# A change to a kernel

A Trainium2 kernel in raw Bass. Each change is traced through the code before it is run; then its result is given, and at the end why.

## The inputs

From the reference program:

~~~python
D_MODEL = 1024
BATCH = 1
SEQ = 256
DEPTH = 2
HEAD_DIM = 64
A_HEADS = 4
IDX_HEADS = 8
IDX_DIM = 64
DSA_TOPK_MAX = 256
DSA_IDX_SCALE = (IDX_HEADS ** -0.5) * (IDX_DIM ** -0.5)
B_HEADS = 4
MOBA_BLOCK = 256
MOBA_TOPK = 3
MOBA_Q_CHUNK = 64
C_HEADS = 8
Q_BLOCK = 128
D_FF = 2816
ROPE_THETA = 10000.0
RMS_EPS = 1e-6
A_WIDTH = A_HEADS * HEAD_DIM
B_WIDTH = B_HEADS * HEAD_DIM
C_WIDTH = C_HEADS * HEAD_DIM
MIX_WIDTH = A_WIDTH + B_WIDTH + C_WIDTH
IN_SIZES = (A_WIDTH, HEAD_DIM, HEAD_DIM, IDX_HEADS * IDX_DIM, IDX_DIM, IDX_HEADS,
            B_WIDTH, B_WIDTH, B_WIDTH,
            C_WIDTH, C_WIDTH, C_WIDTH, C_HEADS, C_WIDTH)
IN_WIDTH = sum(IN_SIZES)
POOL_WIDTH = 512
POOL_WINDOWS = (2, 4, 8, 16)
POOL_GROUPS = len(POOL_WINDOWS)
POOL_GROUP_DIM = POOL_WIDTH // POOL_GROUPS
GLA_HEADS = 4
GLA_DK = 64
GLA_DV = 128
GLA_KEY_WIDTH = GLA_HEADS * GLA_DK
GLA_VAL_WIDTH = GLA_HEADS * GLA_DV
GLA_GATE_RANK = 16
GLA_GATE_TAU = 16.0
GLA_CHUNK = 64
MLA_HEADS = 8
def setup_inputs(seed=0):
    out = dict(first_inputs(seed))
    for name, value in second_inputs(seed + 1).items():
        if name != "x":
            out[name + "_2"] = value
    return out
def setup_inputs(seed=0):
    import zlib
    import numpy as np
    out = dict(_drawn_inputs(seed))
    spreads = {}
    factors = {'a_q_norm': 3.562,
     'a_k_norm': 3.149,
     'b_q_norm': 3.802,
     'b_k_norm': 4.117,
     'c_q_norm': 3.568,
     'c_k_norm': 3.326,
     'norm_post_mix_2': 2.733,
     'norm_post_ffn_2': 3.663,
     'pool_scale_2': 3.296,
     'gla_norm_2': 5.078,
     'mla_q_norm_2': 8.0,
     'mla_kv_norm_2': 8.0}
    for name, (base, spread) in spreads.items():
        noise = np.random.default_rng([zlib.crc32(name.encode()), seed]).standard_normal(out[name].shape)
        drawn = base * np.exp(spread * noise) if base else spread * noise
        out[name] = __import__('jax').numpy.asarray(drawn.astype(out[name].dtype))
    for name, factor in factors.items():
        out[name] = (out[name] * factor).astype(out[name].dtype)
    return out
~~~

## The kernel

This version passes the check below. Parts that the changes do not touch are left out, as marked.

~~~python
from contextlib import ExitStack
import math
import numpy as np
import concourse.bass as bass
from concourse import mybir
F32 = mybir.dt.float32
F32R = mybir.dt.float32r
BF16 = mybir.dt.bfloat16
I32 = mybir.dt.int32
U32 = mybir.dt.uint32
ALU = mybir.AluOpType
ACT = mybir.ActivationFunctionType
AX_X = mybir.AxisListType.X
# ... lines 14 to 25 left out
MIX1 = (("I_Q", 384, 512), ("A_Q", 0, 256), ("A_K", 256, 64), ("A_V", 320, 64), ("I_K", 896, 64),
# ... lines 27 to 29 left out
I_Q, A_Q, A_K, A_V, I_K, I_W, C_F, C_Q, C_K, C_V, B_Q, B_K, C_G, B_V = (
# ... lines 31 to 155 left out
def build(nc, w, out):
    with ExitStack() as ctx:
# ... lines 158 to 186 left out
        ps = ctx.enter_context(nc.psum_tensor("ps", [P, 8, 512], F32))
# ... lines 188 to 217 left out
        S = {n: sem(n) for n in (
            "post_mean", "post_root", "turn_done", "thi_ready", "tlo_ready", "rows_ready", "gmean", "groot",
            "proj_ready", "normed", "rope_ready", "cqk_ready", "qkT_done", "qkT_ready",
            "idx_done", "relu_ready", "idx_used", "mask_ready", "absz_ready", "ln_ready", "logf_ready",
            "cum_done", "aug_ready", "scores_done", "max_ready", "exp_ready", "pT_done", "pT_ready", "o_done",
# ... lines 223 to 241 left out
        def piece_lo(dve, i, q):
# ... lines 243 to 245 left out
            nc.vector.tensor_tensor(w_lo[:, i, a:a + n], raw[:, i, a:a + n], w_hi[:, i, a:a + n].bitcast(F32),
                                    ALU.subtract).then_inc(low_ready if last else first_lo, 1)
# ... lines 248 to 254 left out
        def split_lo(dve, i):
            if i >= NP_:
                return
            dve.wait_ge(high_ready, i + 1)
            s, n = i % RING, n_of(i)
            nc.vector.tensor_tensor(w_lo[:, s, 0:n], raw[:, s, 0:n], w_hi[:, s, 0:n].bitcast(F32),
                                    ALU.subtract).then_inc(low_ready, 1)
# ... lines 262 to 302 left out
        proj = region(0, (TT, IN1))
# ... lines 304 to 306 left out
        log_f = region(10656, (TT, P))
# ... lines 308 to 310 left out
        forget_rest = proj[:, 0, I_Q:I_Q + SEQ]
# ... lines 312 to 332 left out
        z_f, z_abs, z_ln = (stat[:, 80 + 16 * i:96 + 16 * i].rearrange("p (t n) -> p t n", t=TT) for i in range(3))
# ... lines 334 to 345 left out
        def score_all(n):
            return ps[:, 0:2, :].rearrange("p b (c n) -> p b c n", c=2)[:, :, :, 0:n]
        def row_block(bl, t):
# ... lines 349 to 355 left out
            return proj[:, t, c0:c0 + P]
        def batches1():
            out_ = []
            def head(qb, kb, hd, qt, nk, shared):
                r = slice(64 * (hd % 2), 64 * (hd % 2) + 64)
                return (qkT[r, qb + hd // 2, qt * P:(qt + 1) * P], qkT[r, kb + (0 if shared else hd // 2), 0:nk])
            for name, qb, kb, vc, h0, gate, shared in (("c", 12, 16, C_V, 0, True, False), ("c", 12, 16, C_V, 4, True, False),
                                                       ("a", 0, 2, A_V, 0, False, True), ("b", 8, 10, B_V, 0, False, False)):
                for qt in range(TT):
                    nk = (qt + 1) * P
                    mix0 = {"a": 0, "b": 256, "c": 512}[name] + 64 * h0
                    out_.append(dict(
                        kind=name, qt=qt, nk=nk, scale=1.0, p=p1, pT=pT1,
                        main=[head(qb, kb, h0 + i, qt, nk, shared) for i in range(4)],
                        aug=[(head_rows[:, h0 + i:h0 + i + 1].to_broadcast([P, P]), forget[:, 0:nk]) for i in range(4)] if gate else None,
                        v=[[proj[:, kt, vc + (0 if shared else 64 * (h0 + i)):vc + (0 if shared else 64 * (h0 + i)) + 64]
# ... lines 372 to 374 left out
        def batches2():
            out_ = []
            for h0 in (0, 4):
                for qt in range(TT):
                    nk = (qt + 1) * P
                    out_.append(dict(
                        kind="m", qt=qt, nk=nk, scale=96 ** -0.5, p=p2, pT=pT2,
                        main=[(mla_qT[0:96, h0 + i, qt * P:(qt + 1) * P], mla_kT[0:96, h0 + i, 0:nk]) for i in range(4)],
# ... lines 383 to 425 left out
        def _(pe):
# ... lines 427 to 641 left out
            def batch_scores(b):
                for k in range(4):
                    q, key = b["main"][k]
                    nc.tensor.matmul(score_bank(k, b["nk"]), q, key, start=k < 2, stop=False, skip_group_check=True)
                if b["aug"] is not None:
                    for k in range(4):
                        q, key = b["aug"][k]
                        nc.tensor.matmul(score_bank(k, b["nk"]), q, key, start=False, stop=False, skip_group_check=True)
                for k in range(4):
                    d = score_bank(k, b["nk"])
                    if b["kind"] == "a":
                        m = nc.tensor.matmul(d, neg_ident[:, :], unsel[:, b["qt"], 0:b["nk"]],
                                             start=False, stop=True, skip_group_check=True)
                    else:
                        m = nc.tensor.matmul(d[:, b["nk"] - P:b["nk"]], neg_ident[:, :], later_bf[:, :], start=False,
# ... lines 657 to 677 left out
            def mixer1(s, i0):
# ... lines 679 to 690 left out
                def index_scores(*units):
                    qt = IDX_UNITS[units[0]][0]
                    nk = (qt + 1) * P
# ... lines 694 to 696 left out
                    for x in range(2):
                        for u in units:
                            hd = IDX_UNITS[u][1][x]
                            r = slice(64 * (hd % 2), 64 * (hd % 2) + 64)
                            mm = nc.tensor.matmul(ps[:, IDX_BANK[u], x * SEQ:x * SEQ + nk], qkT[r, 3 + hd // 2, qt * P:(qt + 1) * P],
                                                  qkT[r, 7, 0:nk], start=x == 0, stop=True, skip_group_check=True)
# ... lines 703 to 725 left out
                def after_part(m):
# ... lines 727 to 729 left out
                    if m == 5:
                        pe.wait_ge(S["qkT_ready"], 3)
                        index_scores(0, 1)
                        pe.wait_ge(S["logf_ready"], 1)
                        upto_all = const[:, CONST_AT["upto"][0]:CONST_AT["upto"][0] + SEQ]
                        nc.tensor.matmul(ps[:, 1, 0:SEQ], log_f[:, 0, :], upto_all, start=True, stop=False, skip_group_check=True)
                        nc.tensor.matmul(ps[:, 1, P:SEQ], log_f[:, 1, :], cst("upto"), start=False, stop=True,
# ... lines 737 to 787 left out
            def mixer2(s, l, i0):
# ... lines 789 to 804 left out
                def gla_sums():
                    pe.wait_ge(S["logf_ready"], 1)
# ... lines 807 to 997 left out
        def _(act):
            due = Due()
            def next_x(s, c, wait=True):
                if wait:
                    act.wait_ge(h_ready, due("h_ready"))
                nc.scalar.activation(x_hi(c), h[:, c, :], ACT.Copy, scale=gains[:, s, c:c + 1]).then_inc(xhi_ready, 1)
            def square(src, c):
                nc.scalar.activation(squares[:, c, :], src, ACT.Square).then_inc(sq_ready, 1)
            def post_gain(s, c, src):
                nc.scalar.activation(gained[:, c, :], src, ACT.Copy, scale=gains[:, POST_GAIN[s], c:c + 1]).then_inc(gained_ready, 1)
            def turned_hi(mdue, n, gain, dst, o=0, bank=0, singly=False):
                for c in range(n):
                    if c % 2 == 0:
                        act.wait_ge(S["turn_done"], mdue("turn_done"))
                    m = nc.scalar.activation(dst[:, o + c, 0, :], ps[:, bank + (c if singly else c // 2), (c % 2) * SEQ:(c % 2 + 1) * SEQ], ACT.Copy,
                                             scale=gain[:, c:c + 1])
# ... lines 1014 to 1024 left out
            def ffn(s, i0, post_norm):
                due("root_ready")
                for p in range(2 * STEPS):
# ... lines 1028 to 1034 left out
                        act.wait_ge(scaled_ready, due("scaled_ready"))
                        nc.scalar.activation(g_tmp, g_tmp, ACT.Silu).then_inc(silu_ready, 1)
                    else:
                        act.wait_ge(hid_ready, due("hid_ready"))
                        nc.scalar.copy(hid_hl[:, p - 1:p + 1, 0, :], u_tmp.rearrange("p (f n) -> p f n", f=2)).then_inc(hidhi_ready, 1)
                    if s == 0 and p == 2:
                        act.dma_start(pos_i[:, :], w["pos"]).then_inc(pos_in, 16)
                        act.dma_start(const[:, SETUP_W:], w["const"][:, SETUP_W:]).then_inc(tables_in, 16)
                        act.dma_start(small1[:, :, :], w["small1"]).then_inc(small1_in, 16)
                        act.dma_start(small2[:, :], w["small2"][0]).then_inc(small2_in, 16)
                    if s == 0 and p == 6:
                        act.wait_ge(const_in, 16)
                        nc.scalar.activation(neg_ident[:, :], ident, ACT.Copy, scale=NEG).then_inc(setup_done, 1)
                        nc.scalar.copy(later_bf[:, :], cst("later")).then_inc(setup_done, 1)
                        act.wait_ge(tables_in, 16)
                        nc.scalar.copy(head_rows[:, :], cst("head_rows")).then_inc(setup_done, 1)
                    if s == LAST and p in (7, 10, 13, 16):
                        n = (p - 7) // 3
                        act.wait_ge(hrows_done, n + 1)
                        nc.scalar.copy(h_rows[:, n // 2, 512 * (n % 2):512 * (n % 2) + 512], ps[:, 7, :]).then_inc(hrows_ready, 1)
                    if s == 0 and p == 2 * STEPS - 2:
                        act.wait_ge(ang_set, 1)
                        for x in range(2):
                            nc.scalar.activation(rope2[:, x], rope2_ang[:, x], ACT.Sin).then_inc(sin_set, 1)
                if s == LAST:
                    for x in range(2 * len(DOWN_ROWS) - 3):
                        split_hi(act, i0 + 2 * STEPS + x + 3)
                        if x == len(DOWN_ROWS) - 1:
                            for t in range(TT):
                                row_square(0, t)
                    for t in range(TT):
                        act.wait_ge(token_done, t + 1)
                        row_square(1, t)
                    return
                for q in range(KC // 2):
                    split_hi(act, i0 + 2 * STEPS + 3 * q + 3)
                    split_hi(act, i0 + 2 * STEPS + 3 * q + 4)
                    for c in (2 * q, 2 * q + 1):
                        if post_norm and q == KC // 2 - 1:
                            wait_chunk(act, s, c)
                            square(ps[:, down_bank(c), 0:SEQ], c)
                        elif post_norm:
                            act.wait_ge(h_ready, due("h_ready"))
                            square(gained[:, c, :], c)
                        else:
                            next_x(s + 1, c)
                            if c < KC - 2:
                                square(h[:, c, :], c)
                    if q < KC // 2 - 1:
                        split_hi(act, i0 + 2 * STEPS + 3 * q + 5)
                        if post_norm:
                            for c in (2 * q, 2 * q + 1):
                                post_gain(s, c, gained[:, c, :])
                if post_norm:
                    for c in (KC - 2, KC - 1):
                        post_gain(s, c, ps[:, down_bank(c), 0:SEQ])
                    due("root_ready")
                    split_hi(act, i0 + 2 * STEPS + 14)
                    after_post(s)
                else:
                    for c in (KC - 2, KC - 1):
                        square(h[:, c, :], c)
# ... lines 1097 to 1107 stand in the diff
                act.wait_ge(S["pT_done"], pT_before[i] + 2)
                nc.scalar.copy(batches[i]["pT"][:, 1, :], ps[:, 3, :]).then_inc(S["pT2_ready"], 1)
            def evacuate(i0, m):
                (g, last), (c0, n, _, _) = groups_of(WIN1)[m], WIN1[m]
                if not last:
                    return
                act.wait_ge(part_used, i0 + m + 1)
                if g == 0:
                    act.wait_ge(root_ready, due("root_ready"))
                for t in range(TT):
                    e = nc.scalar.activation(proj[:, t, c0:c0 + n], ps[:, 4 + 2 * (g % 2) + t, 0:n], ACT.Copy, scale=rstd[:, t:t + 1])
                e.then_inc(S["proj_ready"], 1)
            def mixer1(s, l, i0):
                mdue = Due()
                act.wait_ge(tables_in, 16)
                act.wait_ge(gains_scaled, 1)
                act.wait_ge(sets_clear, MIXERS_BEFORE[s])
                c_gain = small1[:, l, 392:394]
                def group_squares(c0, n, buf):
                    sq = buf[:, 0:2 * n].rearrange("p (t n) -> p t n", t=TT)
                    for t in range(TT):
                        nc.scalar.activation(sq[:, t, :], proj[:, t, c0:c0 + n], ACT.Square).then_inc(S["gsq_ready"], 1)
                def qk_copy(u):
                    blks, _, bank = QK_UNITS[u]
                    n = len(blks) * SEQ
                    act.wait_ge(S["qkT_done"], u + 1)
                    dst = qkT[:, blks[0]:blks[0] + len(blks), :].rearrange("p a b -> p (a b)")
                    if blks[0] >= 12:
                        x = blks[0] // 16
                        e = nc.scalar.activation(dst, ps[:, bank, 0:n], ACT.Copy, scale=c_gain[:, x:x + 1])
                    else:
                        e = nc.scalar.copy(dst, ps[:, bank, 0:n])
                    e.then_inc(S["qkT_ready"], 1)
                def relu(u):
                    qt, _ = IDX_UNITS[u]
                    act.wait_ge(S["idx_done"], u + 1)
                    if u >= 2:
                        act.wait_ge(S["idx_used"], u - 1)
                    nk = (qt + 1) * P
                    nc.scalar.activation(relu_r[:, u % 2, :, 0:nk], ps[:, IDX_BANK[u], :].rearrange("p (a n) -> p a n", a=2)[:, :, 0:nk],
                                         ACT.Relu).then_inc(S["relu_ready"], 1)
                def weights(i):
                    batch_weights(B1, i)
                def turned_p(i):
                    batch_turned(B1, i)
                def exponentials_next():
                    nc.scalar.activation(stat[:, 209:210], ones_col[:, 0:1], ACT.Exp)
                def forget_terms():
                    act.wait_ge(S["cum_done"], 1)
                    cum = ps[:, 1, 0:SEQ]
                    nc.scalar.copy(forget[:, :], cum).then_inc(S["aug_ready"], 1)
                def within_part(m):
                    if m == 4:
                        act.wait_ge(S["absz_ready"], 1)
                        nc.scalar.activation(z_ln, z_abs, ACT.Exp, scale=-1.0).then_inc(S["ln_ready"], 1)
                        act.wait_ge(S["ln_ready"], 1)
                        nc.scalar.activation(z_abs, z_ln, ACT.Ln, bias=1.0).then_inc(S["ln_ready"], 1)
                        exponentials_next()
                    if m == 5:
                        qk_copy(2)
                    if m == 7:
                        relu(4)
# ... lines 1170 to 1175 left out
                def after_part(m):
# ... lines 1177 to 1185 left out
                    if m in (3, 5, 7):
# ... lines 1187 to 1189 left out
                        group_squares(*{3: (A_Q, 320), 5: (C_Q, 512), 7: (C_K, 512)}[m], squares_early)
# ... lines 1191 to 1219 left out
                    if m == 13:
                        act.wait_ge(S["proj_ready"], 7)
                        for t in range(TT):
                            gate = proj[:, t, C_G:C_G + 512]
# ... lines 1224 to 1241 left out
            def mixer2(s, l, i0):
# ... lines 1243 to 1246 left out
                def evac(m, logits=ACT.Sigmoid):
# ... lines 1248 to 1251 left out
                    for a, b, func in ((0, G_R, ACT.Copy), (G_R, POOL_U, ACT.Silu), (POOL_U, GATES, ACT.Copy), (GATES, IN2, logits)):
# ... lines 1253 to 1255 left out
                        for t in range(TT):
                            dst = gates[:, t, a - GATES:b - GATES] if a >= GATES else proj2[:, t, a:b]
                            e = nc.scalar.activation(dst, ps[:, 4 + 2 * (g % 2) + t, a - c0:b - c0], func, scale=rstd[:, t:t + 1])
                    e.then_inc(S["proj_ready"], 1)
                def evac_queries(m):
# ... lines 1261 to 1263 left out
                    for t in range(TT):
                        e = nc.scalar.activation(qf[:, t, c0:c0 + n], ps[:, 4 + 2 * (g % 2) + t, 0:n], ACT.Copy, scale=group_rs[:, t:t + 1])
                    e.then_inc(S["proj_ready"], 1)
                def evac_keys(m):
# ... lines 1268 to 1271 left out
                    for t in range(TT):
                        heads_ = ps[:, 4 + 2 * (g % 2) + t, :].rearrange("p (c n) -> p c n", n=P)
                        nc.scalar.activation(k_full[:, t, :].rearrange("p (c n) -> p c n", n=96)[:, h0:h0 + 4, 0:64], heads_[:, :, 0:64],
                                             ACT.Copy, scale=group_rs[:, 2 + t:3 + t])
                        e = nc.scalar.activation(v2[:, t, :].rearrange("p (c n) -> p c n", n=64)[:, h0:h0 + 4, :], heads_[:, :, 64:128],
                                                 ACT.Copy, scale=group_rs[:, 2 + t:3 + t])
# ... lines 1278 to 1288 left out
                def within_part(m):
# ... lines 1290 to 1292 left out
                    if m == 9:
                        act.wait_ge(S["cums_done"], 1)
                        act.wait_ge(S["logf_ready"], 1)
                        nc.scalar.activation(e_up, ps[:, 0, :], ACT.Exp, scale=1 / 16).then_inc(S["exps_ready"], 1)
                        nc.scalar.activation(e_down, ps[:, 0, :], ACT.Exp, scale=-1 / 16).then_inc(S["exps_ready"], 1)
                        nc.scalar.activation(e_end, ps[:, 1, :], ACT.Exp, scale=1 / 16).then_inc(S["exps_ready"], 1)
                        nc.scalar.activation(decay.rearrange("p a b -> p (a b)"), ps[:, 2, 0:8], ACT.Exp, scale=1 / 16).then_inc(S["exps_ready"], 1)
# ... lines 1300 to 1312 left out
                def after_part(m):
# ... lines 1314 to 1342 left out
                    if m == 6:
                        act.wait_ge(S["absz_ready"], 1)
                        nc.scalar.activation(la_t[:, :, :], la_t[:, :, :], ACT.Exp, scale=-1.0).then_inc(S["ln_ready"], 1)
                        act.wait_ge(S["ln_ready"], 1)
                        nc.scalar.activation(la_t[:, :, :], la_t[:, :, :], ACT.Ln, bias=1.0).then_inc(S["ln_ready"], 1)
# ... lines 1348 to 1412 left out
        def _(dve):
            due = Due()
            chain = [0]
            def step(ins):
                chain[0] += 1
                ins.then_inc(dve_step, 1)
                dve.wait_ge(dve_step, chain[0])
# ... lines 1420 to 1422 left out
            def next_x_lo(s, c):
                dve.wait_ge(xhi_ready, due("xhi_ready"))
                nc.vector.scalar_tensor_tensor(x_lo(c), h[:, c, :], gains[:, s, c:c + 1], x_hi(c).bitcast(F32), ALU.mult,
                                               ALU.subtract).then_inc(xlo_ready, 1)
            def add_square(c, last=KC - 1):
# ... lines 1428 to 1433 left out
                else:
                    step(m)
            def token_roots(bank):
                dve.wait_ge(sum_done, due("sum_done"))
                step(nc.vector.tensor_scalar(eps_ms, ps[:, bank, 0:TT], EPS / D, EPS * EPS, ALU.mult, ALU.add))
                nc.vector.tensor_scalar(rstd, ps[:, bank, 0:TT], 1 / D, EPS, ALU.mult, ALU.add).then_inc(mean_ready, 1)
            def row_factor(bank):
                dve.wait_ge(bcast_done, due("bcast_done"))
                step(nc.vector.tensor_copy(row_b, ps[:, bank, SEQ:2 * SEQ]))
            def post_norm(s, bank, scaled, part, after, added=0):
                for c in range(added, KC - 1):
                    if c == 3:
                        split_lo(dve, part)
# ... lines 1447 to 1479 left out
                split_lo(dve, after)
                for c in range(KC):
                    dve.wait_ge(sq_ready, due("sq_ready"))
                for n in (4, 2):
                    step(nc.vector.tensor_tensor(squares[:, 0:n, :], squares[:, 0:n, :], squares[:, n:2 * n, :], ALU.add))
                nc.vector.tensor_tensor(acc, squares[:, 0, :], squares[:, 1, :], ALU.add).then_inc(acc_ready, 1)
            def turned_lo(mdue, n, gain, dst, o=0, bank=0, singly=False):
                for c in range(n):
                    if singly or c % 2 == 0:
                        dve.wait_ge(S["thi_ready"], mdue("thi_ready"))
                    m = nc.vector.scalar_tensor_tensor(dst[:, o + c, 1, :], ps[:, bank + (c if singly else c // 2), (c % 2) * SEQ:(c % 2 + 1) * SEQ],
                                                       gain[:, c:c + 1], dst[:, o + c, 0, :].bitcast(F32), ALU.mult, ALU.subtract)
                    if singly or c % 2 == 1 or c == n - 1:
                        m.then_inc(S["tlo_ready"], 1)
            def last_rows(i0):
# ... lines 1495 to 1497 left out
                for x in range(2 * len(DOWN_ROWS) - 3):
                    split_lo(dve, i0 + 2 * STEPS + x + 3)
                    if x == len(DOWN_ROWS) - 1:
                        dve.wait_ge(last_gain_in, 16)
                        for t in range(TT):
                            dve.wait_ge(outsq_ready, t + 1)
                            gain_rows(0, t)
                            step(nc.vector.scalar_tensor_tensor(eps_ms[:, t:t + 1], group_ss[:, t:t + 1], 1 / D, eps_ms[:, t:t + 1], ALU.mult, ALU.add))
                for t in range(TT):
# ... lines 1507 to 1509 left out
                    step(gain_rows(1, t))
# ... lines 1511 to 1515 left out
            def ffn(s, i0, post_norm_):
                def both(dst, p):
# ... lines 1518 to 1524 left out
                    return nc.vector.tensor_reduce(dst.rearrange("p (f n) -> p f n", f=2), ps[:, b:b + 2, :].rearrange("p b (x n) -> p b n x", x=2),
                                                   AX_X, ALU.add).then_inc(up_free, 1)
# ... lines 1527 to 1534 left out
                def hidden_lo(j):
                    dve.wait_ge(hidhi_ready, due("hidhi_ready"))
                    nc.vector.tensor_tensor(hid_hl[:, 2 * j:2 * j + 2, 1, :], u_tmp.rearrange("p (f n) -> p f n", f=2),
                                            hid_hl[:, 2 * j:2 * j + 2, 0, :].bitcast(F32), ALU.subtract).then_inc(hidlo_ready, 1)
                both(g_tmp, 0)
                if s == 0:
                    for c in range(5, KC):
                        add_square(c)
                    split_lo(dve, i0 + 3)
                    both(u_tmp, 1)
                    split_lo(dve, i0 + 4)
                if CHUNKWISE[s]:
                    both(u_tmp, 1)
                    split_lo(dve, i0 + 3)
                token_roots(STATS_FFN)
                due("root_ready")
                if CHUNKWISE[s]:
                    split_lo(dve, i0 + 4)
                elif s:
                    split_lo(dve, i0 + 3)
# ... lines 1555 to 1557 left out
                if s and not CHUNKWISE[s]:
                    split_lo(dve, i0 + 4)
                hidden(0)
                for j in range(1, STEPS):
                    both(g_tmp, 2 * j)
                    hidden_lo(j - 1)
                    scaled_gate(j)
                    split_lo(dve, i0 + 2 * j + 3)
                    both(u_tmp, 2 * j + 1)
                    hidden(j)
                    split_lo(dve, i0 + 2 * j + 4)
                    if s == 0 and j == 4:
                        angles()
                    if s == 0 and j in (5, 6):
                        in_half_turns(j - 5)
                    if s == 0 and j in (7, 8):
                        narrowed(j - 7)
                    if s == 0 and j == 9:
                        query_gains()
                hidden_lo(STEPS - 1)
                if s == LAST:
                    last_rows(i0)
                    return
                for q in range(KC // 2):
                    if post_norm_ and q == KC // 2 - 1:
                        add_square(KC - 4, KC - 2)
                        add_square(KC - 3, KC - 2)
                        split_lo(dve, i0 + 2 * STEPS + 3 * q + 3)
                        split_lo(dve, i0 + 2 * STEPS + 3 * q + 4)
                        break
                    split_lo(dve, i0 + 2 * STEPS + 3 * q + 3)
                    if q < KC // 2 - 1:
                        split_lo(dve, i0 + 2 * STEPS + 3 * q + 4)
                    for c in (2 * q, 2 * q + 1):
                        b = down_bank(c)
                        t = gained[:, c, :]
                        wait_chunk(dve, s, c)
                        m = nc.vector.tensor_reduce(t, ps[:, b, :].rearrange("p (x n) -> p n x", x=2), AX_X, ALU.add)
                        if post_norm_:
                            m.then_inc(h_ready, 1)
                            if c >= 2:
                                add_square(c - 2)
                            continue
                        step(m)
                        step(nc.vector.scalar_tensor_tensor(t, t, 0.5, row_b, ALU.mult, ALU.mult))
                        nc.vector.tensor_tensor(h[:, c, :], h[:, c, :], t, ALU.add).then_inc(h_ready, 1)
                        if c >= KC - 2:
                            next_x_lo(s + 1, c)
                        elif c % 2:
                            next_x_lo(s + 1, c - 1)
                            next_x_lo(s + 1, c)
                            if c < KC - 1:
                                add_square(c - 1)
                                add_square(c)
                    if q < KC // 2 - 1:
                        split_lo(dve, i0 + 2 * STEPS + 3 * q + 5)
                if post_norm_:
                    post_norm(s, STATS_FFN, True, i0 + 2 * STEPS + 13, i0 + 2 * STEPS + 14, KC - 2)
                else:
                    split_lo(dve, i0 + 2 * STEPS + 13)
                    add_square(KC - 2)
                    add_square(KC - 1)
                    split_lo(dve, i0 + 2 * STEPS + 14)
            def batch_maxima(batches, i):
                b = batches[i]
                dve.wait_ge(S["scores_done"], i + 1)
# ... lines 1624 to 1633 stand in the diff
            def batch_values(batches, i):
                b = batches[i]
                dve.wait_ge(S["o_done"], i + 1)
                r_inv = row_sum(i)
                step(nc.vector.reciprocal(r_inv, r_inv))
                nc.vector.tensor_tensor(b["out"].rearrange("p (a b) -> p a b", a=4), ps[:, 2, 0:256].rearrange("p (a b) -> p a b", a=4),
                                        r_inv.unsqueeze(2).to_broadcast([P, 4, 64]), ALU.mult).then_inc(S["o_ready"], 1)
            def mixer1(s, l, i0):
                mdue = Due()
                dve.wait_ge(tables_in, 16)
                dve.wait_ge(small1_in, 16)
                dve.wait_ge(sets_clear, MIXERS_BEFORE[s])
                token_roots(STATS_MIX)
                due("root_ready")
                def head_means(heads_, buf):
                    n = 2 * heads_
                    dve.wait_ge(S["gsq_ready"], mdue("gsq_ready", 2))
                    step(nc.vector.tensor_reduce(group_ss[:, 0:n], buf[:, 0:64 * n].rearrange("p (h n) -> p h n", n=64), AX_X, ALU.add))
                    nc.vector.tensor_scalar(group_rs[:, 0:n], group_ss[:, 0:n], 1 / 64, EPS, ALU.mult, ALU.add).then_inc(S["gmean"], 1)
                def scale_heads(x, heads_):
                    dve.wait_ge(S["groot"], mdue("groot"))
                    for t in range(TT):
                        xt = x[:, t, :].rearrange("p (h n) -> p h n", n=64)
                        m = nc.vector.tensor_tensor(xt, xt, group_rs[:, t * heads_:(t + 1) * heads_].unsqueeze(2).to_broadcast([P, heads_, 64]),
                                                    ALU.mult)
                    return m
                def gain_heads(x, first, n, g):
                    for t in range(TT):
                        src = x[:, t, 64 * first:64 * (first + n)].rearrange("p (h n) -> p h n", n=64)
                        m = nc.vector.tensor_tensor(src, src, head_gain(l)[:, g:g + 1, :].to_broadcast([P, n, 64]), ALU.mult)
                    m.then_inc(S["normed"], 1)
                negmask = cst("negmask")
                def add_index(u):
                    qt, hds = IDX_UNITS[u]
                    nk = (qt + 1) * P
                    dve.wait_ge(S["relu_ready"], u + 1)
                    for x, hd in enumerate(hds):
                        base_ = negmask[:, SEQ - nk:SEQ] if (u % 4, x) == (0, 0) else score[:, qt, 0:nk]
                        ins = nc.vector.scalar_tensor_tensor(score[:, qt, 0:nk], relu_r[:, u % 2, x, 0:nk], w_idx[:, qt, hd:hd + 1],
                                                             base_, ALU.mult, ALU.add)
                        if x == 0:
                            step(ins)
                        else:
                            ins.then_inc(S["idx_used"], 1)
                            dve.wait_ge(S["idx_used"], u + 1)
                rounds = [(qt, r) for qt in range(TT) for r in range(TOPK // 8)]
                def top_rounds(n):
                    for _ in range(n):
                        qt, r = rounds.pop(0)
                        nk = (qt + 1) * P
                        src = score[:, qt, 0:nk] if r == 0 else work[:, qt, 0:nk]
                        step(nc.vector.max(top8, src))
                        step(nc.vector.match_replace(work[:, qt, 0:nk], top8, src, NEG))
# ... lines 1687 to 1692 stand in the diff
                    dve.wait_ge(S["aug_ready"], 2)
                    nc.vector.tensor_copy(forget[32:64, :], forget_rest[32:64, :])
                    step(nc.vector.tensor_copy(forget[64:128, :], forget_rest[64:128, :]))
                    nc.vector.tensor_tensor(forget[64:128, :], forget_rest[64:128, :], forget[64:128, :],
                                            ALU.subtract).then_inc(S["aug_ready"], 1)
                def maxima(i):
                    batch_maxima(B1, i)
                def turned_p(i):
                    batch_turned(B1, i)
                def weighed(i):
                    batch_values(B1, i)
                def within_part(m):
                    if m == 7:
                        scale_heads(proj[:, :, C_Q:C_Q + 512], 8).then_inc(S["cqk_ready"], 1)
                        add_index(4)
                        add_index(5)
                    if m >= 10:
                        turned_p(m - 10)
                    if m == 14:
                        for t in range(TT):
                            dve.wait_ge(S["gate_ready"], t + 1)
                            dve.wait_ge(S["o_ready"], 4)
                            c = mixed[:, t, 512:1024]
                            nc.vector.tensor_tensor(c, c, proj[:, t, C_G:C_G + 512], ALU.mult).then_inc(S["gated"], 1)
                    if 8 <= m <= 13:
                        top_rounds(2)
                def after_part(m):
                    if m == 3:
                        head_means(5, squares_early)
                        nc.vector.tensor_scalar(w_idx, proj[:, :, I_W:I_W + 8], IDX_SCALE, None, ALU.mult)
                        for t in range(TT):
                            z = nc.vector.tensor_tensor(z_f[:, t, :], proj[:, t, C_F:C_F + 8], small1[:, l, 384:392], ALU.add)
                        step(z)
                        nc.vector.scalar_tensor_tensor(z_abs, z_f, -1.0, z_f, ALU.mult, ALU.max).then_inc(S["absz_ready"], 1)
                    if m == 8:
                        scale_heads(proj[:, :, C_K:C_K + 512], 8).then_inc(S["cqk_ready"], 1)
                    if m >= 9:
                        maxima(m - 9)
                    if m == 12:
                        step(scale_heads(proj[:, :, B_Q:C_G], 8))
                        gain_heads(proj[:, :, B_Q:C_G], 0, 4, 2)
                        gain_heads(proj[:, :, B_Q:C_G], 4, 4, 3)
                    if m == 14:
# ... lines 1736 to 1753 stand in the diff
                        head_means(8, squares_early)
                    if m == 6:
                        add_index(2)
                        add_index(3)
                        forget_terms()
                    if m == 7:
# ... lines 1760 to 1765 stand in the diff
                        head_means(8, ffn_tmp)
                for m in range(len(WIN1)):
                    within_part(m)
                    after_part(m)
                turned_p(5)
                maxima(6)
                weighed(5)
                split_lo(dve, i0 + 18)
                turned_p(6)
                turned_lo(mdue, 2, ones_col, m_hl, bank=3)
                maxima(7)
                weighed(6)
                split_lo(dve, i0 + 19)
                turned_p(7)
                weighed(7)
                turned_lo(mdue, 2, ones_col, m_hl, o=2, bank=2, singly=True)
                due("sq_ready", KC)
                for c in range(KC):
                    wait_chunk(dve, s, c)
                    nc.vector.tensor_tensor(h[:, c, :], h[:, c, :], mixer_out(c), ALU.add).then_inc(h_ready, 1)
                    if c:
                        next_x_lo(s + 1, c - 1)
                next_x_lo(s + 1, KC - 1)
                split_lo(dve, i0 + 20)
                split_lo(dve, i0 + 21)
            def mixer2(s, l, i0):
                mdue = Due()
                dve.wait_ge(tables_in, 16)
                dve.wait_ge(small2_in, 16 * (l + 1))
                dve.wait_ge(sets_clear, MIXERS_BEFORE[s])
                if CHUNKWISE[s]:
                    split_lo(dve, i0 + 3)
                token_roots(STATS_MIX)
                due("root_ready")
                def row_means(seen, col, n):
                    dve.wait_ge(S["gsq_ready"], seen)
                    nc.vector.tensor_scalar(group_rs[:, col:col + 2], group_ss[:, col:col + 2], 1 / n, EPS, ALU.mult,
                                            ALU.add).then_inc(S["gmean"], 1)
                def log_decay():
                    dve.wait_ge(S["gz_done"], 1)
                    for t in range(TT):
                        m = nc.vector.tensor_tensor(la[:, t, :], ps[:, 2, t * 256:(t + 1) * 256], b_gla, ALU.add)
                    step(m)
                    nc.vector.scalar_tensor_tensor(la_t, la, -1.0, la, ALU.mult, ALU.max).then_inc(S["absz_ready"], 1)
                def log_decay_end():
                    dve.wait_ge(S["ln_ready"], 2)
                    nc.vector.scalar_tensor_tensor(la, la, 0.0, la_t, ALU.min, ALU.subtract).then_inc(S["logf_ready"], 1)
                def decayed():
                    dve.wait_ge(S["proj_ready"], 3)
                    dve.wait_ge(S["exps_ready"], 3)
                    eu, ed, ee = (v.rearrange("p (t n) -> p t n", t=TT) for v in (e_up, e_down, e_end))
                    nc.vector.scalar_tensor_tensor(q_dec, proj2[:, :, G_Q:G_Q + 256], 0.125, eu, ALU.mult, ALU.mult).then_inc(S["decayed_ready"], 1)
                    nc.vector.tensor_tensor(k_inv, proj2[:, :, G_K:G_K + 256], ed, ALU.mult).then_inc(S["decayed_ready"], 1)
                    nc.vector.tensor_tensor(k_end, proj2[:, :, G_K:G_K + 256], ee, ALU.mult).then_inc(S["decayed_ready"], 1)
                def gla_mask_states():
                    dve.wait_ge(S["att_done"], 1)
                    mask = cst("chunk_upto").bitcast(U32).unsqueeze(1).to_broadcast([P, 4, P])
                    for par in range(2):
                        nc.vector.copy_predicated(attm[:, par], mask, ps[:, 2 + par, :].rearrange("p (a b) -> p a b", a=4)).then_inc(S["att_ready"], 1)
                    dve.wait_ge(S["kv_done"], 1)
                    dve.wait_ge(S["exps_ready"], 4)
                    for n in range(3):
# ... lines 1828 to 1844 left out
                def gla_means():
                    dve.wait_ge(S["gosq_ready"], 2)
                    step(nc.vector.tensor_reduce(group_ss[:, 4:12], ffn_tmp[:, 0:1024].rearrange("p (h n) -> p h n", n=P), AX_X, ALU.add))
# ... lines 1848 to 1859 left out
                def branch(n):
# ... lines 1861 to 1871 left out
                    else:
                        step(nc.vector.tensor_tensor(gate, gate, y, ALU.mult))
# ... lines 1874 to 1886 left out
                def after_part(m):
# ... lines 1888 to 1891 left out
                    if m == 10:
                        dve.wait_ge(S["decayed_ready"], 3)
                        step(nc.vector.memset(attm, 0.0))
                        return
                    if m == 11:
                        gla_mask_states()
                        split_lo(dve, i0 + 13)
# ... lines 1899 to 1906 left out
                    if m or not CHUNKWISE[s]:
                        split_lo(dve, i0 + m + 3)
# ... lines 1909 to 1927 left out
                split_lo(dve, i0 + 3)
                split_lo(dve, i0 + 4)
                post_norm(s, STATS_MIX, False, i0 + 5, i0 + 6)
            def angles():
                dve.wait_ge(const_in, 16)
                dve.wait_ge(pos_in, 16)
                step(nc.vector.tensor_copy(pos_f[:, :], pos_i[:, :]))
                for t in range(TT):
                    step(nc.vector.tensor_scalar(ang[:, t, :], cst("freq"), pos_f[:, t:t + 1], None, ALU.mult))
            def in_half_turns(x):
                step(nc.vector.tensor_scalar(turns, ang[:, :, :], 1 / TWO_PI, 0.25 * x, ALU.mult, ALU.add))
                step(nc.vector.tensor_scalar(turns, turns, 12582912.0, None, ALU.add))
                step(nc.vector.tensor_scalar(rope2_turns[:, x], turns, -12582912.0, None, ALU.add))
                step(nc.vector.scalar_tensor_tensor(rope2_ang[:, x], rope2_turns[:, x], -TURN1, ang[:, :, :], ALU.mult, ALU.add))
            def narrowed(x):
                r = rope2_ang[:, x]
                step(nc.vector.scalar_tensor_tensor(r, rope2_turns[:, x], -TURN2, r, ALU.mult, ALU.add))
                step(nc.vector.scalar_tensor_tensor(r, rope2_turns[:, x], -TURN3, r, ALU.mult, ALU.add))
                step(nc.vector.tensor_scalar(r, r, math.pi / 2 * (x == 1), 3.1415925, ALU.add, ALU.min))
                step(nc.vector.tensor_scalar(r, r, -3.1415925, None, ALU.max))
                if x == 1:
                    nc.vector.memset(rope2_pad[:, :], 0.0).then_inc(ang_set, 1)
            def query_gains():
                dve.wait_ge(small1_in, 16)
                for c, n in ((0, 64), (128, 64), (392, 1)):
                    step(nc.vector.tensor_scalar(small1[:, :, c:c + n], small1[:, :, c:c + n], 0.125, None, ALU.mult))
# ... lines 1954 to 1966 left out
            split_lo(dve, 2)
# ... lines 1968 to 1975 left out
        def _(pool):
            due = Due()
            chain = [0]
            def step(ins):
                chain[0] += 1
                ins.then_inc(pool_step, 1)
                pool.wait_ge(pool_step, chain[0])
            def rotate(src, heads_, half, cos, sin, dst, ta, tb):
# ... lines 1984 to 1989 left out
                step(nc.gpsimd.tensor_tensor(b, src, s, ALU.mult))
                nc.gpsimd.tensor_tensor(dst[:, :, 0, :], a[:, :, 0, :], b[:, :, 1, :], ALU.subtract)
                step(nc.gpsimd.tensor_tensor(dst[:, :, 1, :], a[:, :, 1, :], b[:, :, 0, :], ALU.add))
# ... lines 1993 to 1998 left out
            def rope1(c0, heads_, dst, t):
                cos, sin = (cst(x).rearrange("p (t n) -> p t n", t=TT) for x in ("cos", "sin"))
                rotate(proj[:, t, c0:c0 + 64 * heads_].rearrange("p (h x n) -> p h x n", x=2, n=32), heads_, 32, cos[:, t, :], sin[:, t, :],
# ... lines 2002 to 2004 left out
            for s, (tag, l, i0) in enumerate(STAGES):
# ... lines 2006 to 2011 left out
                if tag == "mix":
# ... lines 2013 to 2023 left out
                    rope1(A_Q, 5, qk_a[:, 0, 0:320], 0)
                    group_roots(mdue, group_rs[:, 0:16])
                    rope1(A_Q, 5, qk_a[:, 1, 0:320], 1)
# ... lines 2027 to 2033 left out
                    for c in range(KC):
                        pool.wait_ge(sq_ready, SQUARES[s] + c + 1)
                        if c:
# ... lines 2037 to 2039 left out
                            else:
                                step(m)
# ... lines 2042 to 2104 left out
~~~

## The check

Each version is built for the chip and then run in the instruction-level simulator with its race detector on. The run must end, and the outputs must be finite and agree with the reference within bounds. A version can fail by a data race, a semaphore race, a deadlock, NaN or inf, wrong values, a read of memory that it has not written, or a refusal by the build. The simulator fills memory that was never written with NaN and refuses most reads of bytes that still belong to an earlier tile.

## Change 1, to the kernel above

~~~diff
--- before.py
+++ after.py
@@ -1097,11 +1097,12 @@
                     split_hi(act, i0 + 2 * STEPS + 14)
             def batch_weights(batches, i):
                 b = batches[i]
-                act.wait_ge(S["max_ready"], i + 1)
                 if i:
                     act.wait_ge(S["pT_done"], pT_before[i])
                 for k in range(4):
                     x = slot_of(k)
+                    if k % 2 == 0:
+                        act.wait_ge(S["max_ready"], 2 * i + 1 + k // 2)
                     nc.scalar.activation(b["p"][:, x, 0:b["nk"]], score_bank(k, b["nk"]), ACT.Exp, bias=neg_max(i)[:, x:x + 1],
                                          scale=b["scale"], accum_out=row_sum(i)[:, k:k + 1]).then_inc(S["exp_ready"], 1)
             def batch_turned(batches, i):
@@ -1624,10 +1625,12 @@
                 mx = neg_max(i)
                 top = mx.rearrange("p (a b) -> p a b", a=2)
                 if b["scale"] == 1.0:
-                    nc.vector.tensor_reduce(top, score_all(b["nk"]), AX_X, ALU.max, negate=True).then_inc(S["max_ready"], 1)
+                    for c in range(2):
+                        nc.vector.tensor_reduce(top[:, :, c], score_all(b["nk"])[:, :, c, :], AX_X, ALU.max,
+                                                negate=True).then_inc(S["max_ready"], 1)
                     return
                 step(nc.vector.tensor_reduce(top, score_all(b["nk"]), AX_X, ALU.max))
-                nc.vector.tensor_scalar(mx, mx, -b["scale"], None, ALU.mult).then_inc(S["max_ready"], 1)
+                nc.vector.tensor_scalar(mx, mx, -b["scale"], None, ALU.mult).then_inc(S["max_ready"], 2)
             def batch_turned(batches, i):
                 dve.wait_ge(S["pT_done"], pT_before[i] + 1)
                 nc.vector.tensor_copy(batches[i]["pT"][:, 0, :], ps[:, 2, :]).then_inc(S["pT_ready"], 1)
@@ -1687,6 +1690,13 @@
                         if r == TOPK // 8 - 1:
                             nc.vector.tensor_tensor(unsel[:, qt, 0:nk], work[:, qt, 0:nk], score[:, qt, 0:nk],
                                                     ALU.is_equal).then_inc(S["mask_ready"], 1)
+                def log_forget():
+                    step(nc.vector.memset(log_f, 0.0))
+                    dve.wait_ge(S["ln_ready"], 2)
+                    step(nc.vector.scalar_tensor_tensor(z_ln, z_f, 0.0, z_abs, ALU.min, ALU.subtract))
+                    for x in range(3):
+                        f = nc.vector.tensor_scalar(log_f[:, :, 32 * x:32 * x + 8], z_ln, -1.0, None, ALU.mult)
+                    f.then_inc(S["logf_ready"], 1)
                 def forget_terms():
                     dve.wait_ge(S["aug_ready"], 1)
                     nc.vector.tensor_tensor(forget_rest, ps[:, 1, 0:SEQ], forget[:, :], ALU.subtract).then_inc(S["aug_ready"], 1)
@@ -1736,18 +1746,6 @@
                         turned_lo(mdue, 4, ones_col, m_hl, o=4, bank=4)
                     if m >= 10:
                         weighed(m - 10)
-                    split_lo(dve, i0 + m + 3)
-                    if m == 3:
-                        step(scale_heads(proj[:, :, A_Q:A_V], 5))
-                        gain_heads(proj[:, :, A_Q:A_V], 0, 4, 0)
-                        gain_heads(proj[:, :, A_Q:A_V], 4, 1, 1)
-                    if m == 4:
-                        step(nc.vector.memset(log_f, 0.0))
-                        dve.wait_ge(S["ln_ready"], 2)
-                        step(nc.vector.scalar_tensor_tensor(z_ln, z_f, 0.0, z_abs, ALU.min, ALU.subtract))
-                        for x in range(3):
-                            f = nc.vector.tensor_scalar(log_f[:, :, 32 * x:32 * x + 8], z_ln, -1.0, None, ALU.mult)
-                        f.then_inc(S["logf_ready"], 1)
                     if m == 5:
                         add_index(0)
                         add_index(1)
@@ -1760,6 +1758,12 @@
                         head_means(8, squares_early)
                         add_index(6)
                         add_index(7)
+                    split_lo(dve, i0 + m + 3)
+                    if m == 3:
+                        log_forget()
+                        step(scale_heads(proj[:, :, A_Q:A_V], 5))
+                        gain_heads(proj[:, :, A_Q:A_V], 0, 4, 0)
+                        gain_heads(proj[:, :, A_Q:A_V], 4, 1, 1)
                     if m in (8, 9):
                         top_rounds(2)
                     if m == 11:
~~~

### Trace

1. The hunks, in order.
 - ACT `batch_weights`: the one wait `max_ready >= i + 1` becomes two, before k = 0 and k = 2, for `2 * i + 1 + k // 2`. The exps read PSUM banks 0-1 and `neg_max(i)`.
 - DVE `batch_maxima`: when the scale is 1.0, one reduction over `score_all` becomes two, c = 0 and 1, each incrementing `max_ready` by 1. The scaled path now increments by 2.
 - DVE `mixer1`: a new helper `log_forget` on `log_f`, `z_ln`, `z_f`, `z_abs`, `ln_ready` and `logf_ready`.
 - DVE `after_part`: the old `split_lo`, m == 3 and m == 4 blocks are removed from the front.
 - DVE `after_part`: `split_lo(dve, i0 + m + 3)` and the m == 3 block return after the m == 5, 6, 7 blocks, with `log_forget()` at m == 3.

2. Semaphore count of `max_ready`. For B1, batch 0 brings it to 1 and 2, and ACT waits for 1 at k = 0 and 2 at k = 2. Batch 3 brings 7 and 8, with waits 7 and 8. Batch 7 brings 15 and 16, with waits 15 and 16. For B2 the single `then_inc(S["max_ready"], 2)` gives 2, 4, ..., 8 for four batches. Its waits 1 and 2 of batch 0 are both met by one increment. One engine, DVE, makes all printed increments, in queue order. Any other waiter would be in left-out lines; none is printed. The counts agree.

3. Does the wait before k = 0 cover k = 1, and is the right maximum ready? `score_all` views banks 0:2 as `p b c n`, with b the bank and c the half. `top` is `p (a b)`, a = 2, so `top[:, :, c]` writes slots c and 2 + c. The PE uses `start=k < 2`: two first matmuls with cleared bits, which implies k = 0 and k = 1 open different banks, since a second start in one bank would clear the first group's bits. So k = 0, 1 are half 0 of banks 0 and 1, and k = 2, 3 are half 1. The bodies of `slot_of` and `score_bank` are left out, but on this reading k // 2 equals c. Values would be right.

4. Operands of the new reductions. Output is [P, 2] with step 2 in SBUF, input [P, 2, nk] in PSUM, reduced over X. nk is 128 or 256. There is a single PSUM input, and the reduction and negation are those of the old line. The output bytes of c = 1 (slots 1, 3) are disjoint from the bias values ACT reads for k = 0, 1 (slots 0, 2). No byte race arises on `neg_max`.

5. What does ACT touch between the first and the second increment? Batch 0, nk = 128: DVE issues the c = 0 reduction, then at once the c = 1 reduction; no wait stands between them. On `max_ready` = 1 ACT starts k = 0: it reads `score_bank(0, 128)`, bank 0, partitions 0-127. The c = 1 reduction reads `score_all(128)[:, :, 1, :]`, banks 0 and 1, partitions 0-127. Both are in flight after the same event, the completion of c = 0.

6. Does anything order the pair? ACT's next wait on DVE, `max_ready >= 2`, is at k = 2, after the exps of k = 0 and k = 1 are issued. DVE has no wait on `exp_ready` in `batch_maxima`. `pT_done` for i > 0 concerns earlier batches. So the exp of k = 0 in bank 0 and of k = 1 in bank 1 are unordered with the DVE read of those banks. The columns are disjoint, so is it harmless? The Trainium skill's PSUM page says it is not: ScalarE and VectorE on one bank and 32-partition quadrant at once collide, reads against reads included, whether they touch the same bytes or disjoint columns, and colliding readers mostly get wrong data. The old single reduction finished both banks before its one increment, so the removed order was the one that kept the engines apart.

7. A middle batch and the last: i = 3 (kind "c", qt = 1) has nk = 256. The c = 1 reduction covers 512 columns across banks 0 and 1, a longer window. i = 7 (kind "b") repeats it. Kind "m" batches keep one reduction and an increment only after the scaled step, so B2 is clear of it.

8. Neighbouring code shows the same discipline: `batch_turned` gives ACT bank 3 and DVE bank 2. `forget_terms` on DVE waits for `aug_ready` 1, that is, ACT's copy out of bank 1, before reading bank 1. These support the concern but do not settle how the detector treats read against read.

9. `log_forget` at m == 3: can it wait for ever? It needs `ln_ready` 2, made by ACT in `within_part(4)` after `absz_ready` 1. DVE makes `absz_ready` in the earlier m == 3 block of the same `after_part`, ahead of `log_forget`. Does ACT reach `within_part(4)` without the later `gain_heads`? The printed part of ACT's `after_part(3)` has `group_squares`, which feeds `head_means(5, ...)` already passed. `split_lo(i0 + 6)` precedes `log_forget`, so PE has parts up to i0 + 6. ACT's and PE's remaining lines there are left out; no printed line closes a cycle.

10. Bytes of `log_forget`. `z_ln` is written after ACT's Ln has read it (`ln_ready` 2), and `z_f` was stepped. The memset of `log_f` is stepped before the columns. PE reads `log_f` after `logf_ready` 1 at its m == 5. The memset is one part earlier than before; other owners of region 10656 stand in left-out lines, so an overlay cannot be checked here.

11. Does the later `split_lo` starve PE? At m = 5 it follows `add_index(0)`, `(1)`, with parts to i0 + 7 already split. These need `relu_ready` 2, fed by PE's `index_scores(0, 1)` after part 5. At m = 6 parts to i0 + 8 are split; at m = 7 parts to i0 + 9, and `head_means` and `add_index(6)`, `(7)` need PE no further than about part 7. Two parts of lead remain.

12. Moved m == 3 order: `scale_heads` takes its `groot` due as before, since `log_forget` takes none from `mdue`. The columns C_F and A_Q..A_V are separate from `log_f` and `stat`.

13. Weighing: the only unclosed fault in printed lines is step 6, and it arises on each of the eight B1 batches, because both instructions are released by one event. The counts, values and operands hold. Unseen lines around `log_f` and ACT's order are a smaller risk. The forecast is a PSUM bank conflict between ACT's exp of k = 0 or 1 and DVE's second reduction, provided that the detector counts reads against reads.

Verdict before the run: it fails with a data race (chance of passing: 17 in 100).

### Result

The version failed with a data race.

~~~text
PsumBankConflict: PSUM bank conflict (core 0): Activation READ(ps) and the earlier DVE READ(ps) both use PSUM bank 0, partitions 0-31, and nothing orders them: the earlier instruction is DVE instruction #247 and engine Activation is only synchronized with DVE instructions through #246.
Prior Instruction I-14955 : DVE TensorReduce out=[dt.float32@stat_set+145:[[212, 128], [2, 2]]] in=[dt.float32@ps_set+256:[[4096, 128], [512, 2], [1, 128]]] op=AluOpType.max axis=AxisListType.X negate=True  update:S[max_ready]++1
Current Instruction I-12484 : ACT Activation wait:S[max_ready]>=1 out=[dt.float32@arena_set+10656:[[18976, 128], [1, 128]], dt.float32@stat_set+148:[[212, 128], [1, 1]]] in=[dt.float32@ps_set:[[4096, 128], [1, 128]], dt.float32@stat_set+144:[[212, 128], [1, 1]], 1, 0] func=ActivationFunctionType.Exp  update:S[exp_ready]++1
~~~

## Trying a fix

Step 6 found this: DVE #247 is the c = 1 reduction (`ps_set+256`), and Activation, at `max_ready` >= 1, is synchronized only through #246. Splitting by bank, with both increments awaited before k = 1, separates the banks and keeps k = 0 early.

~~~diff
--- before.py
+++ after.py
@@ -1102,6 +1102,6 @@
                 for k in range(4):
                     x = slot_of(k)
-                    if k % 2 == 0:
-                        act.wait_ge(S["max_ready"], 2 * i + 1 + k // 2)
+                    if k < 2:
+                        act.wait_ge(S["max_ready"], 2 * i + 1 + k)
                     nc.scalar.activation(b["p"][:, x, 0:b["nk"]], score_bank(k, b["nk"]), ACT.Exp, bias=neg_max(i)[:, x:x + 1],
                                          scale=b["scale"], accum_out=row_sum(i)[:, k:k + 1]).then_inc(S["exp_ready"], 1)
@@ -1627,5 +1627,5 @@
                 if b["scale"] == 1.0:
                     for c in range(2):
-                        nc.vector.tensor_reduce(top[:, :, c], score_all(b["nk"])[:, :, c, :], AX_X, ALU.max,
+                        nc.vector.tensor_reduce(top[:, c, :], score_all(b["nk"])[:, c, :, :], AX_X, ALU.max,
                                                 negate=True).then_inc(S["max_ready"], 1)
                     return
~~~

The exp of k = 0 reads bank 0 and bias slot 0, both finished at the first increment, while DVE reads bank 1 and writes slots 2 and 3. The exps of k = 1, 2, 3 follow both reductions. Counts stay two per batch, and the order of `exp_ready` is unchanged. The risk left is an unseen waiter on `max_ready`, or a fault of the earlier `log_forget` that lies in left-out lines. Chance of passing: 88 in 100.

The patched version passed the check.

The run confirms that the bank split, with ACT's waits moved to k = 0 and k = 1, clears the conflict, and that no further fault shows in the simulator; the patched version was not run on a chip. It cures the fault: the exp of k = 0 may still overlap the second reduction, which now reads the other bank. It gives up the early start that the change gave k = 1. The moved `log_forget` and `split_lo` passed with the rest and were not tested alone.

## Why change 1 failed

The deciding rule is in the message and in the Trainium skill's PSUM page: two engines on one bank and 32-partition quadrant at once collide, reads against reads and disjoint columns included. By that page a chip raises `PSUM_COLLISION` and colliding reads mostly return wrong data. Before the change, one reduction covered both banks and ACT waited for its single increment with `act.wait_ge(S["max_ready"], i + 1)`, ahead of all four exps.

The trace in hindsight. The forecast was right. Step 6 decided it, with step 5 supplying the pair the message names. Step 8's doubt about read against read is settled: the checker reports READ against READ. The bank and half of k = 0 and the slots of c = 1, inferred in steps 3 and 4 with `score_bank` and `slot_of` left out, agree with the addresses in the message. Steps 9, 10 and 11 rested partly on left-out lines; the patched version keeps `log_forget` and the later `split_lo` unchanged, so those doubts close in the simulator only.

To carry over. When one PSUM reduction with one increment is split so that ScalarE can start early, check that the parts still to run share no bank and 32-partition quadrant with what the increment lets ScalarE access: without another ordering, such a pair is a conflict even for reads of disjoint columns.
